# PSUM accumulators for the vector engine's prompt convolutions, a new bank assignment before the mean, and the sample convolution moved wholly to GpSimd

A Trainium2 kernel in raw Bass, reviewed for correctness before it was run.

## The reference

~~~python
import math
import jax, jax.numpy as jnp
from jax import lax
import numpy as np
D_MODEL = 1024
BATCH = 1
SEQ = 256
DEPTH = 1
DEC_BATCH = 8
DEC_SEQ = 8
PAST_LEN = 2048
PAGE_SIZE = 128
D_CONF = D_MODEL
CONF_KERNEL = 31
D_SSM = D_MODEL
SSM_HEAD_DIM = 64
SSM_HEADS = D_SSM // SSM_HEAD_DIM
SSM_GROUPS = 2
SSM_HPG = SSM_HEADS // SSM_GROUPS
SSM_STATE = 128
SSM_CONV = 4
SSD_CHUNK = 128
XBC_DIM = D_SSM + 2 * SSM_GROUPS * SSM_STATE
D_MIX = D_CONF + D_SSM
IN_COLS = 2 * D_CONF + D_SSM + XBC_DIM + SSM_HEADS
MOE_GROUPS = 4
EXPERTS_PER_GROUP = 8
N_EXPERTS = MOE_GROUPS * EXPERTS_PER_GROUP
TOP_K_INNER = 2
D_EXPERT = D_MODEL // 2
EPS = 1e-6
kernel_name = 'hymba_conformer_ssd_hmoe_step'
def rmsnorm(x, g):
    xf = x.astype(jnp.float32)
    y = xf * lax.rsqrt(jnp.mean(xf * xf, axis=-1, keepdims=True) + EPS)
    return (y * g.astype(jnp.float32)).astype(x.dtype)
def layernorm(x, g, b):
    xf = x.astype(jnp.float32)
    mu = jnp.mean(xf, axis=-1, keepdims=True)
    xc = xf - mu
    y = xc * lax.rsqrt(jnp.mean(xc * xc, axis=-1, keepdims=True) + EPS)
    return (y * g.astype(jnp.float32) + b.astype(jnp.float32)).astype(x.dtype)
def causal_dwconv(buf, u, w, b):
    full = jnp.concatenate([buf.astype(u.dtype), u], axis=1)
    out = lax.conv_general_dilated(full, w[:, None, :].astype(u.dtype), window_strides=(1,),
                                   padding='VALID', dimension_numbers=('NWC', 'WIO', 'NWC'),
                                   feature_group_count=u.shape[-1])
    new_buf = full[:, full.shape[1] - (w.shape[0] - 1):]
    return out + b.astype(u.dtype), new_buf
def ssd_scan(x, dt, a, b_in, c_in, h0, chunk):
    bt, L = x.shape[0], x.shape[1]
    nc = L // chunk
    f32 = jnp.float32
    def chunked(t):
        return t.astype(f32).reshape((bt, nc, chunk) + t.shape[2:])
    xc, dtc, bc, cc = chunked(x), chunked(dt), chunked(b_in), chunked(c_in)
    acum = jnp.cumsum(dtc * a.astype(f32), axis=2)
    xdt = xc * dtc[..., None]
    causal = jnp.tril(jnp.ones((chunk, chunk), dtype=bool))[None, None, :, :, None, None]
    seg = acum[:, :, :, None] - acum[:, :, None, :]
    decay = jnp.exp(jnp.where(causal, seg, -jnp.inf))
    cb = jnp.einsum('bcign,bcjgn->bcijg', cc, bc)
    y_diag = jnp.einsum('bcijg,bcijgr,bcjgrp->bcigrp', cb, decay, xdt)
    decay_to_end = jnp.exp(acum[:, :, -1:] - acum)
    states = jnp.einsum('bcjgn,bcjgr,bcjgrp->bcgrpn', bc, decay_to_end, xdt)
    chunk_decay = jnp.exp(acum[:, :, -1])
    def step(h, inp):
        s, d = inp
        return d[..., None, None] * h + s, h
    h_last, h_prev = lax.scan(step, h0.astype(f32),
                              (jnp.moveaxis(states, 1, 0), jnp.moveaxis(chunk_decay, 1, 0)))
    h_prev = jnp.moveaxis(h_prev, 0, 1)
    y_off = jnp.einsum('bcign,bcigr,bcgrpn->bcigrp', cc, jnp.exp(acum), h_prev)
    y = (y_diag + y_off).reshape(x.shape)
    return y.astype(x.dtype), h_last.astype(h0.dtype)
def mixer(h, conf_buf, ssm_buf, ssm_h, w_in, conf_dw_w, conf_dw_b, conf_ln_g, conf_ln_b,
          ssm_conv_w, ssm_conv_b, dt_bias, a_log, d_skip, ssm_norm_g, w_out):
    bt, L, _ = h.shape
    proj = jnp.einsum('bld,de->ble', h, w_in.astype(h.dtype))
    i1, i2, i3, i4 = D_CONF, 2 * D_CONF, 2 * D_CONF + D_SSM, 2 * D_CONF + D_SSM + XBC_DIM
    u_a, u_b, z, xbc, dt_raw = proj[..., :i1], proj[..., i1:i2], proj[..., i2:i3], proj[..., i3:i4], proj[..., i4:]
    u = u_a * jax.nn.sigmoid(u_b)
    v, conf_buf_new = causal_dwconv(conf_buf, u, conf_dw_w, conf_dw_b)
    v = jax.nn.silu(layernorm(v, conf_ln_g, conf_ln_b))
    xbc_c, ssm_buf_new = causal_dwconv(ssm_buf, xbc, ssm_conv_w, ssm_conv_b)
    xbc_c = jax.nn.silu(xbc_c)
    xs = xbc_c[..., :D_SSM].reshape(bt, L, SSM_GROUPS, SSM_HPG, SSM_HEAD_DIM)
    bs = xbc_c[..., D_SSM:D_SSM + SSM_GROUPS * SSM_STATE].reshape(bt, L, SSM_GROUPS, SSM_STATE)
    cs = xbc_c[..., D_SSM + SSM_GROUPS * SSM_STATE:].reshape(bt, L, SSM_GROUPS, SSM_STATE)
    dt = jax.nn.softplus(dt_raw.astype(jnp.float32) + dt_bias.astype(jnp.float32))
    dt = dt.reshape(bt, L, SSM_GROUPS, SSM_HPG)
    a = -jnp.exp(a_log.astype(jnp.float32)).reshape(SSM_GROUPS, SSM_HPG)
    h0 = ssm_h.reshape(bt, SSM_GROUPS, SSM_HPG, SSM_HEAD_DIM, SSM_STATE)
    chunk = math.gcd(L, SSD_CHUNK)
    y, h_new = ssd_scan(xs, dt, a, bs, cs, h0, chunk)
    y = y + d_skip.astype(y.dtype).reshape(SSM_GROUPS, SSM_HPG, 1) * xs
    yz = (y.reshape(bt, L, D_SSM) * jax.nn.silu(z)).reshape(bt, L, SSM_GROUPS, D_SSM // SSM_GROUPS)
    yz = rmsnorm(yz, jnp.ones((D_SSM // SSM_GROUPS,), jnp.float32)).reshape(bt, L, D_SSM)
    y_ssm = yz * ssm_norm_g.astype(yz.dtype)
    out = jnp.einsum('ble,ed->bld', jnp.concatenate([v, y_ssm], axis=-1), w_out.astype(h.dtype))
    h_new = h_new.reshape(bt, SSM_HEADS, SSM_HEAD_DIM, SSM_STATE)
    return out, conf_buf_new, ssm_buf_new, h_new
def hier_moe(h, rg_w, rg_b, re_w, re_b, w_gate, w_up, w_down):
    shp = h.shape
    t = h.reshape(-1, shp[-1])
    tf = t.astype(jnp.float32)
    lg = tf @ rg_w.astype(jnp.float32) + rg_b.astype(jnp.float32)
    pg = jax.nn.softmax(lg, axis=-1)
    grp = jnp.argmax(lg, axis=-1)
    g1 = jnp.take_along_axis(pg, grp[:, None], axis=-1)
    le_all = jnp.einsum('td,gde->tge', tf, re_w.astype(jnp.float32)) + re_b.astype(jnp.float32)
    le = jnp.take_along_axis(le_all, grp[:, None, None], axis=1)[:, 0]
    top_v, top_i = lax.top_k(le, TOP_K_INNER)
    g2 = jax.nn.softmax(top_v, axis=-1)
    eid = grp[:, None] * EXPERTS_PER_GROUP + top_i
    combine = jnp.sum(jax.nn.one_hot(eid, N_EXPERTS, dtype=jnp.float32) * (g1 * g2)[..., None], axis=1)
    combine = combine.astype(t.dtype)
    acc = jnp.zeros_like(t)
    for e in range(N_EXPERTS):
        hid = jax.nn.silu(t @ w_gate[e].astype(t.dtype)) * (t @ w_up[e].astype(t.dtype))
        acc = acc + combine[:, e:e + 1] * (hid @ w_down[e].astype(t.dtype))
    return acc.reshape(shp)
def setup_inputs(seed: int = 0) -> dict:
    key = jax.random.key(seed)
    ks = jax.random.split(key, 32)
    n = jax.random.normal
    f = jnp.float32
    dt0 = jnp.exp(jax.random.uniform(ks[10], (DEPTH, SSM_HEADS), f, math.log(1e-3), math.log(1e-1)))
    return {
        'x_prompt': n(ks[0], (BATCH, SEQ, D_MODEL), f),
        'x_sample': n(ks[1], (DEC_BATCH, DEC_SEQ, D_MODEL), f),
        'state_conf_conv': n(ks[2], (DEPTH, DEC_BATCH, CONF_KERNEL - 1, D_CONF), f),
        'state_ssm_conv': n(ks[3], (DEPTH, DEC_BATCH, SSM_CONV - 1, XBC_DIM), f),
        'state_ssm': 0.5 * n(ks[4], (DEPTH, DEC_BATCH, SSM_HEADS, SSM_HEAD_DIM, SSM_STATE), f),
        'ln_mix': 1.0 + 0.02 * n(ks[5], (DEPTH, D_MODEL), f),
        'w_in': n(ks[6], (DEPTH, D_MODEL, IN_COLS), f) * D_MODEL ** -0.5,
        'conf_dw_w': n(ks[7], (DEPTH, CONF_KERNEL, D_CONF), f) * CONF_KERNEL ** -0.5,
        'conf_dw_b': 0.02 * n(ks[8], (DEPTH, D_CONF), f),
        'conf_ln_g': 1.0 + 0.02 * n(ks[9], (DEPTH, D_CONF), f),
        'conf_ln_b': 0.02 * n(ks[11], (DEPTH, D_CONF), f),
        'ssm_conv_w': n(ks[12], (DEPTH, SSM_CONV, XBC_DIM), f) * SSM_CONV ** -0.5,
        'ssm_conv_b': 0.02 * n(ks[13], (DEPTH, XBC_DIM), f),
        'ssm_dt_bias': dt0 + jnp.log(-jnp.expm1(-dt0)),
        'ssm_a_log': jnp.log(jax.random.uniform(ks[14], (DEPTH, SSM_HEADS), f, 1.0, 16.0)),
        'ssm_d': 1.0 + 0.1 * n(ks[15], (DEPTH, SSM_HEADS), f),
        'ssm_norm_g': 1.0 + 0.02 * n(ks[16], (DEPTH, D_SSM), f),
        'w_out': n(ks[17], (DEPTH, D_MIX, D_MODEL), f) * D_MIX ** -0.5,
        'ln_ffn': 1.0 + 0.02 * n(ks[18], (DEPTH, D_MODEL), f),
        'router_group_w': n(ks[19], (DEPTH, D_MODEL, MOE_GROUPS), f) * D_MODEL ** -0.5,
        'router_group_b': 0.01 * n(ks[20], (DEPTH, MOE_GROUPS), f),
        'router_expert_w': n(ks[21], (DEPTH, MOE_GROUPS, D_MODEL, EXPERTS_PER_GROUP), f) * D_MODEL ** -0.5,
        'router_expert_b': 0.01 * n(ks[22], (DEPTH, MOE_GROUPS, EXPERTS_PER_GROUP), f),
        'expert_w_gate': n(ks[23], (DEPTH, N_EXPERTS, D_MODEL, D_EXPERT), f) * D_MODEL ** -0.5,
        'expert_w_up': n(ks[24], (DEPTH, N_EXPERTS, D_MODEL, D_EXPERT), f) * D_MODEL ** -0.5,
        'expert_w_down': n(ks[25], (DEPTH, N_EXPERTS, D_EXPERT, D_MODEL), f) * D_EXPERT ** -0.5,
        'ln_final': 1.0 + 0.02 * n(ks[26], (D_MODEL,), f),
    }
def reference(x_prompt, x_sample, state_conf_conv, state_ssm_conv, state_ssm,
              ln_mix, w_in, conf_dw_w, conf_dw_b, conf_ln_g, conf_ln_b,
              ssm_conv_w, ssm_conv_b, ssm_dt_bias, ssm_a_log, ssm_d, ssm_norm_g, w_out,
              ln_ffn, router_group_w, router_group_b, router_expert_w, router_expert_b,
              expert_w_gate, expert_w_up, expert_w_down, ln_final):
    bp = x_prompt.shape[0]
    xp, xs = x_prompt, x_sample
    pc, ps, ph, sc, ss, sh = [], [], [], [], [], []
    for l in range(DEPTH):
        lw = (w_in[l], conf_dw_w[l], conf_dw_b[l], conf_ln_g[l], conf_ln_b[l],
              ssm_conv_w[l], ssm_conv_b[l], ssm_dt_bias[l], ssm_a_log[l], ssm_d[l], ssm_norm_g[l], w_out[l])
        mw = (router_group_w[l], router_group_b[l], router_expert_w[l], router_expert_b[l],
              expert_w_gate[l], expert_w_up[l], expert_w_down[l])
        zc = jnp.zeros((bp, CONF_KERNEL - 1, D_CONF), xp.dtype)
        zs = jnp.zeros((bp, SSM_CONV - 1, XBC_DIM), xp.dtype)
        zh = jnp.zeros((bp, SSM_HEADS, SSM_HEAD_DIM, SSM_STATE), state_ssm.dtype)
        mp, c1, c2, c3 = mixer(rmsnorm(xp, ln_mix[l]), zc, zs, zh, *lw)
        xp = xp + mp
        xp = xp + hier_moe(rmsnorm(xp, ln_ffn[l]), *mw)
        msm, d1, d2, d3 = mixer(rmsnorm(xs, ln_mix[l]), state_conf_conv[l], state_ssm_conv[l], state_ssm[l], *lw)
        xs = xs + msm
        xs = xs + hier_moe(rmsnorm(xs, ln_ffn[l]), *mw)
        pc.append(c1); ps.append(c2); ph.append(c3)
        sc.append(d1); ss.append(d2); sh.append(d3)
    y_prompt = rmsnorm(xp, ln_final)
    y_sample = rmsnorm(xs, ln_final)
    return (y_prompt, y_sample, jnp.stack(pc), jnp.stack(ps), jnp.stack(ph),
            jnp.stack(sc), jnp.stack(ss), jnp.stack(sh))
_drawn_inputs = setup_inputs
def setup_inputs(seed=0):
    import zlib
    import numpy as np
    out = dict(_drawn_inputs(seed))
    spreads = {}
    factors = {'conf_ln_g': 12.785,
     'conf_ln_b': 12.994,
     'ssm_norm_g': 9.822,
     'router_group_b': 24.202,
     'router_expert_b': 20.039,
     'ln_final': 7.836,
     'ln_ffn': 5.954}
    for name, (base, spread) in spreads.items():
        noise = np.random.default_rng([zlib.crc32(name.encode()), seed]).standard_normal(out[name].shape)
        drawn = base * np.exp(spread * noise) if base else spread * noise
        out[name] = __import__('jax').numpy.asarray(drawn.astype(out[name].dtype))
    for name, factor in factors.items():
        out[name] = (out[name] * factor).astype(out[name].dtype)
    return out
~~~

## The kernel before

This version passed the check below.

Parts that the change does not touch are left out, as marked.

~~~python
from contextlib import ExitStack
import concourse.bass as bass
from concourse import mybir
ALU = mybir.AluOpType
ACT = mybir.ActivationFunctionType
AX = mybir.AxisListType
F32 = mybir.dt.float32
I32 = mybir.dt.int32
P = 128
D = 1024
KD = D // P
TP = 256
NB, TB = 8, 8
TS = NB * TB
T = TP + TS
TILES = [(0, 128), (128, 128), (256, 64)]
NC = D // P
KW = 31
HIST = KW - 1
SW = 4
SH = SW - 1
H, HD, NS, G = 16, 64, 128, 2
XBC = D + 2 * G * NS
XC_N = XBC // P
C_UA, C_UB, C_Z, C_X, C_DT = 0, D, 2 * D, 3 * D, 3 * D + XBC
SEQ_W = HIST + TB
U_W = HIST + TP + NB * SEQ_W
XSEQ_W = SH + TB
X_W = SH + TP + NB * XSEQ_W
EPS = 1e-6
NE, EG, NG = 32, 8, 4
FE = 512
CAP = 64
MAXPASS = T // CAP
NC_POOL = 6
BIG = 8192.0
R = 6
UNIT = 4096
UNITS = ["ub0", "ua0", "ub1", "ua1", "x0", "x1", "x2", "z0", "z1", "o0", "o1", "o2", "o3"]
N_MIX = len(UNITS)
R_DWB, R_LNG, R_LNB, R_NG, N_PAR = KW, KW + 1, KW + 2, KW + 3, KW + 4
def bank_jobs():
    jobs = [(("xt", r, q), "dve") for r in range(3) for q in range(2)]
    for c in range(NC):
        jobs += [(("in", "b", c), "act")]
        if c == 0:
            jobs += [(("par",), "act"), (("spar",), "act")]
            jobs += [(("cst", h, q), "act") for h in range(2) for q in range(2)]
        jobs += [(("in", "a", c), "act")]
    jobs += [(("in", "dt", 0), "act")]
    for c in range(XC_N):
        jobs += [(("in", "x", c), "act")]
        if c == 0:
            jobs += [(("dtT",), "act")]
        if c == 1:
            jobs += [(("ut", q), "act") for q in range(2)] + [(("us", q), "act") for q in range(2)]
    for c in range(NC):
        jobs += [(("in", "z", c), "act")]
        if c == 1:
            jobs += [(("xtail", q), "act") for q in range(3)] + [(("xs", q), "act") for q in range(3)]
    jobs += [(("mean",), "dve")]
    for r in range(3):
        jobs += [(("xT", r, q), "dve") for q in range(2)] + [(("bT", r), "dve")]
# ... lines 64 to 67 left out
        if r > 0:
            jobs += [(("eb", r, q), "act") for q in range(2 if r < 2 else 1)]
        if r == 1:
            jobs += [(("hpT", q), "act") for q in range(2)]
        if r == 1:
            jobs += [(("yo", q), "dve") for q in range(2)]
        if r < 2:
            jobs += [((kind, r, q), "act" if r == 0 else "dve") for kind in ("yd", "st") for q in range(2)]
    jobs += [(("yds",), "dve")]
    jobs += [(("h0T", 0, q), "act") for q in range(2)]
    for c in range(NC):
        if c + 1 < NC:
            jobs += [(("h0T", c + 1, q), "act") for q in range(2)]
        jobs += [(("sts", c, q), "dve") for q in range(2)]
        jobs += [(("yos", c), "dve")]
    jobs += [(("rms",), "act")]
    jobs += [(("rms1",), "act")]
    jobs += [(("out", r, q), "dve") for r in range(2) for q in range(2)] + [(("outs",), "dve")]
    jobs += [(("h2", r, q), "dve") for r in range(3) for q in range(2)]
    jobs += [(("lg",), "dve"), (("rank",), "dve"), (("slots",), "dve")]
    return jobs
JOBS = bank_jobs()
J = {name: n for n, (name, _) in enumerate(JOBS)}
RANK = {}
for _who in ("act", "dve"):
    for _i, _n in enumerate([n for n, (_, who) in enumerate(JOBS) if who == _who]):
        RANK[_n] = _i
def build(nc, A, O):
    hn_dram = nc.dram_tensor("hn_scratch", (T, D), F32).ap()
    ye_dram = nc.dram_tensor("ye_scratch", (T * 4, D // 2), F32).ap()
    with ExitStack() as ctx:
        def sb(name, shape, dt=F32):
            return ctx.enter_context(nc.sbuf_tensor(name, shape, dt))
        sems = {}
        def S(name):
            if name not in sems:
                sems[name] = ctx.enter_context(nc.semaphore("s_" + name))
            return sems[name]
        bank = [ctx.enter_context(nc.psum_tensor(f"bank{i}", [P, 512], F32)) for i in range(8)]
        ring = sb("ring", [P, R, UNIT])
        xt = sb("xt", [P, 3, D])
        xtf = xt[:, :, :].rearrange("p r d -> p (r d)")
        ra = sb("region_a", [P, NC * U_W + KD * T])
        rb = sb("region_b", [P, XC_N * X_W])
        zz = sb("zz", [P, NC, T])
        vv = sb("vv", [P, NC, T])
        xc = sb("xc", [P, XC_N, T])
        yt = sb("yt", [P, NC, T])
        flat = lambda t: t[:, :, :].rearrange("p c t -> p (c t)")
        zf, vf, xcf, yf = flat(zz), flat(vv), flat(xc), flat(yt)
        ident = sb("ident", [P, P])
        tri = sb("tri", [P, P])
        later = sb("later", [P, P])
        before = sb("before", [P, P])
        trib = sb("trib", [TS, TS])
        laterb = sb("laterb", [TS, TS])
        ones = sb("ones", [P, P])
        bmask = sb("bmask", [TS, NB])
        par = sb("par", [P, NC, N_PAR])
        spar = sb("spar", [P, XC_N, SW + 1])
        lnmix = sb("lnmix", [P, KD])
# ... lines 129 to 131 left out
        dsk = sb("dsk", [P, NC])
        xs = sb("xs", [P, XC_N, TS])
        ssq = sb("ssq", [P, 8])
        rst = sb("rst", [P, 8])
# ... lines 136 to 140 left out
        u = ra[:, 0:NC * U_W].rearrange("p (c t) -> p c t", c=NC)
        u_seq = u[:, :, HIST + TP:].rearrange("p c (b w) -> p c b w", b=NB)
        ht = ra[:, NC * U_W:].rearrange("p (k t) -> p k t", k=KD)
        xb = rb[:, :].rearrange("p (c t) -> p c t", c=XC_N)
        xb_seq = xb[:, :, SH + TP:].rearrange("p c (b w) -> p c b w", b=NB)
        pst, sst, sstate = yf[0:N_PAR, 0:D], zf[0:SW + 1, 0:XBC], vf[0:NB * SH, 0:XBC]
        cstate = [xcf[0:4 * HIST, D * h:D * h + D] for h in range(2)]
        sig = [yf[:, D + T * b:D + T * b + T] for b in range(2)]
        uac = [yf[:, D + 2 * T + T * b:D + 2 * T + T * b + T] for b in range(1)]
        usc = vv[:, :, TP:T]
        tmp = xtf[:, 0:XC_N * TS]
        xs_rows = xtf[0:TS, 768:768 + XBC]
        wdt = xtf[:, 2304:2304 + KD * H].rearrange("p (k h) -> p k h", k=KD)
        uac.append(xtf[:, 2432:2432 + T])
        ut_rows, us_rows = xcf[0:HIST, 0:D], xcf[0:TS, D:2 * D]
        xtail_rows = yf[0:SH, 0:XBC]
        dtr = yf[0:H, 1600:1600 + T]
# ... lines 158 to 186 left out
        def moe(n):
            at[0] += n
            assert at[0] <= NC * U_W + KD * T
            return ra[:, at[0] - n:at[0]]
        r3 = lambda t: t.rearrange("p (r n) -> p r n", r=3)
        lg = r3(moe(3 * 36))
        e1, e2, aa, pos = (r3(moe(3 * NE)) for _ in range(4))
# ... lines 194 to 204 left out
        gcur = [moe(1).bitcast(I32) for _ in range(2)]
        scur = [moe(1).bitcast(I32) for _ in range(2)]
        mcount = moe(1).bitcast(I32)
        sel0 = r3(moe(3 * CAP))
        wait_word = moe(6)
        M_SSUM, M_G1, M_M1, M_M2, M_E, M_R, M_W1, M_W2, M_S1, M_S2, M_T = range(11)
        def toks(r):
            return slice(TILES[r][0], TILES[r][0] + TILES[r][1])
        def bc(ap, shape):
            return ap.to_broadcast(shape)
        def wait(eng, sem, value):
            if isinstance(value, int) and value <= 0:
                return
            eng.wait_ge(sem, value)
        def wait_apart(eng, sem, value):
            eng.wait_ge(S("ident"), 1)
            eng.wait_ge(sem, value)
        filled = S("filled")
        free = {"act": S("act_read"), "dve": S("dve_read")}
        def take(pe, *name):
            n = J[name]
            if n >= 8:
                pe.wait_ge(free[JOBS[n - 8][1]], RANK[n - 8] + 1)
            return bank[n % 8]
        def got(eng, *name):
            eng.wait_ge(filled, J[name] + 1)
            return bank[J[name] % 8]
        def read_of(name):
            n = J[name]
            return free[JOBS[n][1]], RANK[n] + 1
        def after_read(eng, *name):
            eng.wait_ge(*read_of(name))
        ring_in = [S(f"ring_in{s}") for s in range(R)]
        def landed(eng, unit):
            n = UNITS.index(unit)
            eng.wait_ge(ring_in[n % R], 16 * (n // R + 1))
            return ring[:, n % R, :]
        slot_pre = [len([n for n in range(N_MIX) if n % R == s]) for s in range(R)]
        u_slot = [(N_MIX + m) % R for m in range(R)]
        ctx.enter_context(nc.allow_non_contiguous_dma(reason="small parameters and state rows"))
        block = ctx.enter_context(nc.Block())
        w_in = A["w_in"][0].rearrange("(p k) c -> p k c", k=KD)
        w_out = A["w_out"][0].rearrange("(c p) n -> p c n", p=P)
        def expert_src(m, e):
            w = [A["expert_w_gate"], A["expert_w_up"], A["expert_w_down"]][m % 3]
            v = w[0, bass.ds(e, 1)].rearrange("e a b -> (e a) b")
            return v.rearrange("(p k) f -> p (k f)", p=P)
        @block.sync
        def _(sp_):
            def load_x(r, sem):
                t0, n = TILES[r]
                src = A["x_prompt"][0, t0:t0 + n, :] if r < 2 else A["x_sample"].rearrange("b t d -> (b t) d")
                sp_.dma_start(xt[0:n, r, :], src).then_inc(sem, 16)
            for r in range(3):
                load_x(r, S(f"x_in{r}"))
            sp_.dma_start(lnmix[:, :], A["ln_mix"].rearrange("a (p k) -> (a p) k", k=KD)).then_inc(S("mix_in"), 16)
            last = {"ub0": ("in", "a", 3), "ua0": ("in", "a", 3), "ub1": ("in", "a", 7), "ua1": ("in", "a", 7),
                    "x0": ("in", "x", 3), "x1": ("in", "x", 7), "x2": ("in", "x", 11),
                    "z0": ("in", "z", 3), "z1": ("in", "z", 7)}
            col = {"ub": C_UB, "ua": C_UA, "x": C_X, "z": C_Z}
            def slot_free(n):
                if n >= R:
# ... lines 267 to 269 left out
                    elif old[0] == "o":
                        sp_.wait_ge(S("wo_used"), int(old[1]) + 1)
                    else:
                        sp_.wait_ge(filled, J[last[old]] + 1)
            for n, unit in enumerate(UNITS):
                slot_free(n)
                kind, i = unit[:-1], int(unit[-1])
                if kind == "o":
                    dst, src = ring[:, n % R, :].rearrange("p (c n) -> p c n", c=4), w_out[:, 4 * i:4 * i + 4, :]
                else:
                    c0 = col[kind] + 512 * i
                    dst, src = ring[:, n % R, :].rearrange("p (k c) -> p k c", k=KD), w_in[:, :, c0:c0 + 512]
                sp_.dma_start(dst, src).then_inc(ring_in[n % R], 16)
                if n == 1:
                    ld = lambda dst, src: sp_.dma_start(dst, src).then_inc(S("par_in"), 16)
                    ld(pst[0:KW, :], A["conf_dw_w"][0])
                    for row, name in ((R_DWB, "conf_dw_b"), (R_LNG, "conf_ln_g"), (R_LNB, "conf_ln_b"),
                                      (R_NG, "ssm_norm_g")):
                        ld(pst[row:row + 1, :], A[name])
# ... lines 289 to 319 left out
            def expert_unit(i, m):
                b = m // 3
                sp_.wait_ge(S("gu_done") if m % 3 < 2 else S("dn_done"), 2 * i + b - 1)
                sp_.dma_start(ring[:, u_slot[m], :], expert_src(m, 2 * i + b)).then_inc(ring_in[u_slot[m]], 16)
            with sp_.Fori(1, NE // 2 - 1) as i:
# ... lines 325 to 342 left out
            for r, (t0, n) in enumerate(TILES):
                sp_.wait_ge(S("y_final"), r + 1)
                dst = O["y_prompt"][0, t0:t0 + n, :] if r < 2 else O["y_sample"].rearrange("b t d -> (b t) d")
                sp_.dma_start(dst, xt[0:n, r, :]).then_inc(S("y_out"), 16)
            sp_.wait_ge(S("y_out"), 48)
            sp_.wait_ge(S("hp_out"), 16)
        @block.gpsimd
        def _(pool):
# ... lines 351 to 363 left out
            link(pool.memset(xb[:, :, 0:SH], 0.0))
            sel = lambda o, pat, op, fill, base, cm: pool.affine_select(
                out=o, in_=o, compare_op=op, fill=fill, base=base, pattern=pat, channel_multiplier=cm)
            sel(ident[:, :], [[-1, P]], ALU.not_equal, 1.0, 0, 1).then_inc(S("ident"), 1)
            sel(tri[:, :], [[1, P]], ALU.is_ge, 0.0, 0, -1)
            sel(later[:, :], [[1, P]], ALU.is_ge, 1.0, 0, -1)
            sel(before[:, :], [[-1, P]], ALU.is_ge, 1.0, 0, 1)
            sel(trib[:, :], [[1, TS]], ALU.is_ge, 0.0, 0, -1)
            link(sel(laterb[:, :], [[-1, TS]], ALU.is_gt, 0.0, 0, 1))
            for m in (trib, laterb):
                v = m[:, :].rearrange("p (b i) -> p b i", b=NB)
                link(sel(v, [[-TB, NB], [0, TB]], ALU.is_ge, 0.0, 0, 1))
                link(sel(v, [[TB, NB], [0, TB]], ALU.is_ge, 0.0, TB - 1, -1))
            link(sel(bmask[:, :], [[-TB, NB]], ALU.is_ge, 0.0, 0, 1))
            link(sel(bmask[:, :], [[TB, NB]], ALU.is_ge, 0.0, TB - 1, -1))
            pool.memset(dtk[:, :, :], 0.0).then_inc(S("consts"), 1)
            for c in range(NC):
                b = c % 2
                after_read(pool, "in", "a", c)
                pool.tensor_tensor(u[:, c, HIST:HIST + TP], uac[b][:, 0:TP], sig[b][:, 0:TP], ALU.mult)
                link(pool.tensor_tensor(usc[:, c, :], uac[b][:, TP:T], sig[b][:, TP:T], ALU.mult))
                pool.tensor_copy(u_seq[:, c, :, HIST:], usc[:, c, :].rearrange("p (b t) -> p b t", b=NB))\
                    .then_inc(S("glu"), 1)
            pool.wait_ge(S("glu"), NC)
            pool.wait_ge(*read_of(("cst", 1, 1)))
            w4 = lambda w, k, n: bc(w[:, 0:n, k:k + 1].unsqueeze(3), [P, n, NB, TB])
            acc = vv[:, 0:NC_POOL, TP:T].rearrange("p c (b t) -> p c b t", b=NB)
            tmp4 = tmp[:, 0:NC_POOL * TS].rearrange("p (c b t) -> p c b t", c=NC_POOL, b=NB)
            pool.wait_ge(filled, J[("us", 1)] + 1)
            link(pool.tensor_tensor(acc, u_seq[:, 0:NC_POOL, :, 0:TB], w4(par, 0, NC_POOL), ALU.mult))
            link(pool.tensor_tensor(acc, acc, w4(par, R_DWB, NC_POOL), ALU.add))
            for k in range(1, KW):
                link(pool.tensor_tensor(tmp4, u_seq[:, 0:NC_POOL, :, k:k + TB], w4(par, k, NC_POOL), ALU.mult))
                ins = pool.tensor_tensor(acc, acc, tmp4, ALU.add)
                if k < KW - 1:
                    link(ins)
                else:
                    ins.then_inc(S("conv_s"), 1)
            pool.wait_ge(S("conv_s"), 1)
            after_read(pool, "in", "x", XC_N - 1)
            link(pool.tensor_copy(xb_seq[:, :, :, SH:], xs[:, :, :].rearrange("p c (b t) -> p c b t", b=NB)))
            acc = xc[:, :, TP:T].rearrange("p c (b t) -> p c b t", b=NB)
            tmp4 = tmp.rearrange("p (c b t) -> p c b t", c=XC_N, b=NB)
            pool.wait_ge(S("u_out"), 16 * (1 + NB))
            link(pool.tensor_tensor(acc, xb_seq[:, :, :, 0:TB], w4(spar, 0, XC_N), ALU.mult))
            link(pool.tensor_tensor(acc, acc, w4(spar, SW, XC_N), ALU.add))
            for k in range(1, SW):
                link(pool.tensor_tensor(tmp4, xb_seq[:, :, :, k:k + TB], w4(spar, k, XC_N), ALU.mult))
                ins = pool.tensor_tensor(acc, acc, tmp4, ALU.add)
                if k < SW - 1:
                    link(ins)
                else:
                    ins.then_inc(S("xconv_s"), 1)
            pool.wait_ge(S("xconv_s"), 1)
            pool.wait_ge(S("x_out"), 16 * (1 + SH))
            for r, (t0, n) in enumerate(TILES):
                sg = seg if r < 2 else segs
                pool.wait_ge(S("dte"), r + 1)
                after_read(pool, "xT", r, 1)
# ... lines 423 to 461 left out
            def gather_dma(b):
                pool.indirect_dma_start(gat[b], None, hn_dram[:, :],
                                        bass.IndirectOffsetOnAxis(ap=gcur[b][0:CAP, 0:1], axis=0),
                                        bounds_check=T - 1, oob_is_err=False).then_inc(S(f"gath{b}"), 16)
            def scatter_dma(b, sem):
                pool.indirect_dma_start(ye_dram[:, :], bass.IndirectOffsetOnAxis(ap=scur[b][:, 0:1], axis=0),
                                        yo[b], None, bounds_check=4 * T - 1, oob_is_err=False)\
                    .then_inc(sem, 16)
            pool.tensor_copy(gcur[1], gidx[:, 1:2]).then_inc(S("cur"), 1)
            pool.wait_ge(S("cur"), 1)
# ... lines 472 to 516 left out
        def _(pe):
# ... lines 518 to 535 left out
            def parameters_T():
                pe.wait_ge(S("par_in"), 16 * 10)
                pt = take(pe, "par")
                for c in range(NC):
                    ins = pe.transpose(pt[:, N_PAR * c:N_PAR * (c + 1)], pst[:, P * c:P * c + P],
# ... lines 541 to 547 left out
                for h in range(2):
                    for q in range(2):
                        pt = take(pe, "cst", h, q)
                        for c in range(4):
                            cc = 4 * q + c
# ... lines 553 to 560 left out
            pe.wait_ge(S("wdt_in"), 16)
            project(("in", "dt", 0), None, 0)
            for c in range(XC_N):
                project(("in", "x", c), f"x{c // 4}", c % 4)
# ... lines 565 to 570 left out
                if c == 1:
                    pe.wait_ge(S("glu"), NC)
                    for q in range(2):
                        pt = take(pe, "ut", q)
                        for k in range(4):
                            ins = pe.transpose(pt[0:HIST, P * k:P * k + P], u[:, 4 * q + k, TP:TP + HIST],
                                               ident[:, :])
                        ins.then_inc(filled, 1)
                    for q in range(2):
                        pt = take(pe, "us", q)
                        for k in range(4):
                            ins = pe.transpose(pt[0:TS, P * k:P * k + P], usc[:, 4 * q + k, :], ident[:, :])
                        ins.then_inc(filled, 1)
            for c in range(NC):
                project(("in", "z", c), f"z{c // 4}", c % 4)
                if c == 1:
                    after_read(pe, "in", "x", XC_N - 1)
                    for q in range(3):
                        pt = take(pe, "xtail", q)
                        for k in range(4):
                            ins = pe.transpose(pt[0:SH, P * k:P * k + P], xb[:, 4 * q + k, TP:TP + SH], ident[:, :])
                        ins.then_inc(filled, 1)
                    for q in range(3):
                        pt = take(pe, "xs", q)
                        for k in range(4):
                            ins = pe.transpose(pt[0:TS, P * k:P * k + P], xs[:, 4 * q + k, :], ident[:, :])
                        ins.then_inc(filled, 1)
            pe.wait_ge(S("conv"), NC)
            pe.wait_ge(S("conv_s"), 1)
            pe.wait_ge(S("conv_s2"), 1)
            pt = take(pe, "mean")
            for c in range(NC):
                ins = pe.matmul(pt[:, 0:T], ones[:, :], vv[:, c, :], start=c == 0, stop=c == NC - 1)
            ins.then_inc(filled, 1)
            pe.wait_ge(S("xact"), 1)
            for r, (t0, n) in enumerate(TILES):
                m_tri, m_later = (tri, later) if r < 2 else (trib, laterb)
                tt = toks(r)
                for q in range(2):
                    pt = take(pe, "xT", r, q)
                    for k in range(4):
                        ins = pe.transpose(pt[0:n, P * k:P * k + P], xc[:, 4 * q + k, tt], ident[:, :])
                    ins.then_inc(filled, 1)
                pt = take(pe, "bT", r)
                for g in range(G):
                    ins = pe.transpose(pt[0:n, P * g:P * g + P], xc[:, NC + g, tt], ident[:, :])
                ins.then_inc(filled, 1)
                pe.wait_ge(S("dta"), 1)
                pt = take(pe, "acum", r)
                pe.matmul(pt[0:n, 0:H], m_tri[0:n, 0:n], dta[0:n, r, :], start=True, stop=True)
                pe.matmul(pt[0:n, H:2 * H], m_later[0:n, 0:n], dta[0:n, r, :], start=True, stop=True)\
# ... lines 622 to 639 left out
                if r > 0:
                    per = 4 if r < 2 else 8
                    for q in range(NC // per):
                        pt = take(pe, "eb", r, q)
# ... lines 644 to 780 left out
            after_read(pe, "slots")
            pe.wait_ge(free["act"], len([1 for _, who in JOBS if who == "act"]))
            def tokens_T(b):
                for k in range(KD):
# ... lines 785 to 812 left out
            tokens_T(0).then_inc(S("xg_T"), 1)
            def expert(i, b, last=False):
                e = 2 * i + b
                m = [u_slot[3 * b + j] for j in range(3)]
# ... lines 817 to 844 left out
            with pe.If(over > CAP):
                pe.wait_ge(S("xgt"), NE + 1)
                pe.wait_ge(S("yo"), NE)
                with pe.Fori(0, MAXPASS - 1) as q:
                    pe.wait_ge(S("sl_osel"), q + 1)
                    slot_values(bank[0]).then_inc(S("sl_slots"), 1)
                    wait_apart(pe, S("sl_idx"), q + 1)
                    with pe.Fori(0, NE) as e:
# ... lines 853 to 864 left out
        def _(act):
# ... lines 866 to 871 left out
            act.activation(rst[:, 0:3], ssq[:, 0:3], ACT.Sqrt, scale=1.0 / D, bias=ssq[:, 7:8]).then_inc(S("rt"), 1)
            ld = lambda dst, src: act.dma_start(dst, src).then_inc(S("ssm_in"), 16)
            row = lambda name, n: A[name][0:1, :].to_broadcast([P, n])
            ld(dtb[:, :], row("ssm_dt_bias", H))
# ... lines 876 to 912 left out
            act.activation(dtr, pt[0:H, 0:T], ACT.Copy).then_inc(free["act"], 1)
            def rows_out(dst, pt, q):
                act.activation(dst[:, 512 * q:512 * q + 512], pt[0:dst.shape[0], :], ACT.Copy)\
                    .then_inc(free["act"], 1)
            for c in range(XC_N):
                pt = got(act, "in", "x", c)
                act.activation(xb[:, c, SH:SH + TP], pt[:, 0:TP], ACT.Copy)
                act.activation(xs[:, c, :], pt[:, TP:T], ACT.Copy).then_inc(free["act"], 1)
                if c == 0:
                    pt = got(act, "dtT")
# ... lines 923 to 926 left out
                if c == 1:
# ... lines 928 to 933 left out
                    for b in range(NB):
                        act.dma_start(O["new_conf_conv_sample"][0, b, HIST - TB:HIST, :],
                                      us_rows[TB * b:TB * b + TB, :]).then_inc(S("u_out"), 16)
            for c in range(NC):
                pt = got(act, "in", "z", c)
# ... lines 939 to 959 left out
            act.wait_ge(S("x_out"), 16 * (1 + SH))
            act.activation(yt[:, :, :], vv[:, :, :], ACT.Square).then_inc(S("vsq"), 1)
            c4 = lambda t: t[:, :].rearrange("p (c i) -> p c i", c=4)
            for r, (t0, n) in enumerate(TILES):
# ... lines 964 to 1029 left out
            def expert(i, b):
                e = 2 * i + b
                act.wait_ge(S("gu_done"), e + 1)
                wait(act, S("hid"), e - 1)
                act.activation(sil[b], bank[b][0:CAP, :], ACT.Silu).then_inc(S("sil"), 1)
                act.wait_ge(S("hid_T"), e + 1)
                wait(act, S("dn_done"), e - 1)
                act.activation(hidt[b], bank[4 + b][:, 0:4 * CAP].rearrange("p (k s) -> p k s", k=4), ACT.Copy)\
                    .then_inc(S("hidt"), 1)
            for b in range(2):
# ... lines 1040 to 1044 left out
            with act.If(over > CAP):
                with act.Fori(0, MAXPASS - 1) as q:
                    with act.Fori(0, NE) as e:
                        n = q * NE + e
                        act.wait_ge(S("sl_gu"), n + 1)
                        act.activation(sil[0], bank[0][0:CAP, :], ACT.Silu).then_inc(S("sl_sil"), 1)
                        act.wait_ge(S("sl_hT"), n + 1)
                        act.activation(hidt[0], bank[4][:, 0:4 * CAP].rearrange("p (k s) -> p k s", k=4), ACT.Copy)\
                            .then_inc(S("sl_hidt"), 1)
            for r, (t0, n) in enumerate(TILES):
# ... lines 1055 to 1063 left out
        def _(dve):
            own = [0]
            def link(ins):
                own[0] += 1
                ins.then_inc(S("dve_own"), 1)
                dve.wait_ge(S("dve_own"), own[0])
            tt_ = lambda out, a, b, op: dve.tensor_tensor(out, a, b, op)
            stt = lambda out, a, s_, b, op0, op1: dve.scalar_tensor_tensor(out=out, in0=a, scalar=s_, in1=b,
                                                                           op0=op0, op1=op1)
            dve.wait_ge(S("rt"), 1)
            link(dve.reciprocal(rst[:, 3:6], rst[:, 0:3]))
            for r, (t0, n) in enumerate(TILES):
                dve.tensor_scalar(xt[0:n, r, :], xt[0:n, r, :], rst[0:n, 3 + r:4 + r], None, ALU.mult)\
                    .then_inc(S("xn"), 1)
            dve.wait_ge(S("mix_in"), 16)
            for r, (t0, n) in enumerate(TILES):
                for q in range(2):
                    pt = got(dve, "xt", r, q)
                    v = pt[:, :].rearrange("p (k t) -> p k t", k=4)[:, :, 0:n]
                    tt_(ht[:, 4 * q:4 * q + 4, toks(r)], v,
                        bc(lnmix[:, 4 * q:4 * q + 4].unsqueeze(2), [P, 4, n]), ALU.mult).then_inc(free["dve"], 1)
            def conv(src, dst, w, bias_row, taps, chunks, ready, sem, step):
                n = 0
                for c0 in range(0, chunks, 2):
                    ready(c0 + 1)
                    for k in range(taps):
                        for c in (c0, c0 + 1):
                            v, o = src[:, c, k:k + TP], dst[:, c, 0:TP]
                            if k == 0:
                                ins = dve.tensor_scalar(o, v, w[:, c, 0:1], w[:, c, bias_row:bias_row + 1],
                                                        ALU.mult, ALU.add)
                            else:
                                dve.wait_ge(step, n if k == taps - 1 and c > c0 else n - 1)
                                ins = stt(o, v, w[:, c, k:k + 1], o, ALU.mult, ALU.add)
                            if k < taps - 1:
                                ins.then_inc(step, 1)
                                n += 1
                            else:
                                ins.then_inc(sem, 1)
            after_read(dve, "par")
            conv(u, vv, par, R_DWB, KW, NC, lambda c: dve.wait_ge(S("glu"), c + 1), S("conv"), S("tap"))
            after_read(dve, "dtT")
            dve.wait_ge(S("ssm_in"), 16 * 5)
            dve.wait_ge(S("consts"), 1)
            link(tt_(dtk[:, :, :], dtk[:, :, :], bc(dtb[:, :].unsqueeze(1), [P, 3, H]), ALU.add))
            d48 = dtk[:, :, :].rearrange("p r h -> p (r h)")
            stt(sp[:, 0, :], d48, -1.0, d48, ALU.mult, ALU.max).then_inc(S("dt_abs"), 1)
            dve.wait_ge(S("u_out"), 16 * (1 + NB))
            conv(xb, xc, spar, SW, SW, XC_N, lambda c: after_read(dve, "in", "x", c), S("xconv"), S("xtap"))
            seqs = lambda t, c: t[:, c, TP:T].rearrange("p (b t) -> p b t", b=NB)
            def conv_seqs(src, dst, w, bias_row, taps, chunks, sem, step):
                n = 0
                for k in range(taps):
                    for c in chunks:
                        v, o = src[:, c, :, k:k + TB], seqs(dst, c)
                        if k == 0:
                            ins = dve.tensor_scalar(o, v, w[:, c, 0:1], w[:, c, bias_row:bias_row + 1],
                                                    ALU.mult, ALU.add)
                        else:
                            dve.wait_ge(step, n - len(chunks) + 1)
                            ins = stt(o, v, w[:, c, k:k + 1], o, ALU.mult, ALU.add)
                        ins.then_inc(step, 1)
                        n += 1
                dve.wait_ge(step, n)
                dve.sem_inc(sem, 1)
            dve.wait_ge(filled, J[("us", 1)] + 1)
            after_read(dve, "cst", 1, 1)
            conv_seqs(u_seq, vv, par, R_DWB, KW, range(NC_POOL, NC), S("conv_s2"), S("stap"))
            dve.wait_ge(S("dt_exp"), 1)
            link(dve.tensor_scalar(sp[:, 2, :], sp[:, 1, :], 2.0, None, ALU.add))
            link(dve.reciprocal(sp[:, 2, :], sp[:, 2, :]))
            link(tt_(sp[:, 1, :], sp[:, 1, :], sp[:, 2, :], ALU.mult))
            link(tt_(sp[:, 2, :], sp[:, 1, :], sp[:, 1, :], ALU.mult))
            link(dve.tensor_scalar(sp[:, 3, :], sp[:, 2, :], 1.0 / 17, None, ALU.mult))
            for k in (15, 13, 11, 9, 7, 5, 3):
                link(stt(sp[:, 3, :], sp[:, 3, :], 1.0 / k, sp[:, 2, :], ALU.add, ALU.mult))
            link(stt(sp[:, 3, :], sp[:, 3, :], 1.0, sp[:, 1, :], ALU.add, ALU.mult))
            link(dve.tensor_scalar(sp[:, 4, :], d48, 0.0, None, ALU.max))
            link(stt(d48, sp[:, 3, :], 2.0, sp[:, 4, :], ALU.mult, ALU.add))
            stt(dta[:, :, :], dtk[:, :, :], -1.0, bc(alog[:, :].unsqueeze(1), [P, 3, H]), ALU.mult, ALU.mult)\
                .then_inc(S("dta"), 1)
            pt = got(dve, "mean")
            stt(vv[:, :, :], bc(pt[:, 0:T].unsqueeze(1), [P, NC, T]), -1.0 / D, vv[:, :, :], ALU.mult, ALU.add)\
                .then_inc(free["dve"], 1)
            after_read(dve, "mean")
            dve.sem_inc(S("v_mean"), 1)
            for r, (t0, n) in enumerate(TILES):
                sg, m_tri = (seg, tri) if r < 2 else (segs, trib)
                for q in range(2):
                    pt = got(dve, "xT", r, q)
# ... lines 1154 to 1158 left out
                pt = got(dve, "acum", r)
                dve.tensor_scalar(na[0:n, :], pt[0:n, 0:2 * H], -1.0, None, ALU.mult).then_inc(free["dve"], 1)
                pt = got(dve, "cb", r)
                tt_(cbm[0:n, :, 0:n], pt[0:n, 0:2 * P].rearrange("p (g i) -> p g i", g=G)[:, :, 0:n],
# ... lines 1163 to 1176 left out
                if r == 0:
                    after_read(dve, "var")
                    link(dve.reciprocal(yt[:, 0, :], yt[:, 0, :]))
                    tt_(vv[:, :, :], vv[:, :, :], bc(yt[:, 0:1, :], [P, NC, T]), ALU.mult).then_inc(S("v_norm"), 1)
                c4 = lambda t: t[:, :].rearrange("p (c i) -> p c i", c=4)
                if r == 1:
                    after_read(dve, "eb", 1, 1)
# ... lines 1184 to 1205 left out
            pt = got(dve, "yds")
            dve.tensor_copy(yt[:, :, TP:T], pt[:, :].rearrange("p (c i) -> p c i", c=NC)).then_inc(free["dve"], 1)
            after_read(dve, "yds")
            after_read(dve, "eb", 2, 0)
            for c in range(NC):
# ... lines 1211 to 1221 left out
                if c >= 1:
                    dve.wait_ge(S("dve_own"), own[0])
                tt_(ebs[:, c, :], ebs[:, c, :], pt[:, 0:TS], ALU.mult).then_inc(free["dve"], 1)
                after_read(dve, "yos", c)
                ins = tt_(yt[:, c, TP:T], yt[:, c, TP:T], ebs[:, c, :], ALU.add)
# ... lines 1227 to 1353 left out
            def expert(i, b):
                e = 2 * i + b
                dve.wait_ge(S("sil"), e + 1)
                wait(dve, S("hid_T"), e - 1)
                tt_(hid[b], sil[b], bank[b][CAP:P, :], ALU.mult).then_inc(S("hid"), 1)
                dve.wait_ge(S("xg_T"), e + 2)
                wait(dve, S("gu_done"), e)
# ... lines 1361 to 1371 left out
            with dve.If(over > CAP):
                dve.wait_ge(S("scat0"), 16 * NE // 2)
                with dve.Fori(0, MAXPASS - 1) as q:
# ... lines 1375 to 1380 left out
                    dve.wait_ge(S("sl_slots"), q + 1)
                    slot_indices(bank[0]).then_inc(S("sl_idx"), 1)
                    wait_apart(dve, S("sl_idx"), q + 1)
                    with dve.Fori(0, NE) as e:
# ... lines 1385 to 1387 left out
                        dve.wait_ge(S("sl_sil"), n + 1)
                        tt_(hid[0], sil[0], bank[0][CAP:P, :], ALU.mult).then_inc(S("sl_hid"), 1)
                        dve.wait_ge(S("sl_dn"), n + 1)
                        dve.tensor_scalar(yo[0], bank[6][:, :], wsl[:, bass.ds(e, 1)], None, ALU.mult)\
# ... lines 1392 to 1410 left out
_INS = ["x_prompt", "x_sample", "state_conf_conv", "state_ssm_conv", "state_ssm", "ln_mix", "w_in", "conf_dw_w",
# ... lines 1412 to 1414 left out
_OUTS = [("y_prompt", (1, TP, D)), ("y_sample", (NB, TB, D)), ("new_conf_conv_prompt", (1, 1, HIST, D)),
# ... lines 1416 to 1418 left out
def kernel(**inputs):
# ... lines 1420 to 1424 left out
    for name in _INS:
        a = _np.ascontiguousarray(inputs[name])
        arrays[f"in_{name}"] = a
        ins[name] = nc.dram_tensor(f"in_{name}", a.shape, mybir.dt.from_np(a.dtype), kind="ExternalInput").ap()
    for name, shape in _OUTS:
        outs[name] = nc.dram_tensor(f"out_{name}", shape, F32, kind="ExternalOutput").ap()
# ... lines 1431 to 1434 left out
~~~

## The change

The change keeps the running sums of the two prompt convolutions in PSUM banks 6 and 7, so each tap after the first reads PSUM and only the last tap writes SBUF. To free those two banks, all PE jobs before `mean` rotate over banks 0 to 5, and the jobs from `mean` onward use all eight. The sample-sequence Conformer convolution, formerly split between GpSimd and the vector engine, now runs on GpSimd for all eight chunks, which removes `conv_seqs` and `conv_s2`.

~~~diff
--- before.py
+++ after.py
@@ -31,9 +31,8 @@
 NE, EG, NG = 32, 8, 4
 FE = 512
 CAP = 64
 MAXPASS = T // CAP
-NC_POOL = 6
 BIG = 8192.0
 R = 6
 UNIT = 4096
 UNITS = ["ub0", "ua0", "ub1", "ua1", "x0", "x1", "x2", "z0", "z1", "o0", "o1", "o2", "o3"]
@@ -87,8 +86,18 @@
     jobs += [(("lg",), "dve"), (("rank",), "dve"), (("slots",), "dve")]
     return jobs
 JOBS = bank_jobs()
 J = {name: n for n, (name, _) in enumerate(JOBS)}
+N_CONV = J[("mean",)]
+def bank_table():
+    banks, prev, last = [], [], {}
+    for n in range(len(JOBS)):
+        b = n % 6 if n < N_CONV else (n - N_CONV) % 8
+        banks.append(b)
+        prev.append(last.get(b))
+        last[b] = n
+    return banks, prev
+BANK, PREV = bank_table()
 RANK = {}
 for _who in ("act", "dve"):
     for _i, _n in enumerate([n for n, (_, who) in enumerate(JOBS) if who == _who]):
         RANK[_n] = _i
@@ -222,14 +231,14 @@
         filled = S("filled")
         free = {"act": S("act_read"), "dve": S("dve_read")}
         def take(pe, *name):
             n = J[name]
-            if n >= 8:
-                pe.wait_ge(free[JOBS[n - 8][1]], RANK[n - 8] + 1)
-            return bank[n % 8]
+            if PREV[n] is not None:
+                pe.wait_ge(free[JOBS[PREV[n]][1]], RANK[PREV[n]] + 1)
+            return bank[BANK[n]]
         def got(eng, *name):
             eng.wait_ge(filled, J[name] + 1)
-            return bank[J[name] % 8]
+            return bank[BANK[J[name]]]
         def read_of(name):
             n = J[name]
             return free[JOBS[n][1]], RANK[n] + 1
         def after_read(eng, *name):
@@ -386,15 +395,15 @@
                     .then_inc(S("glu"), 1)
             pool.wait_ge(S("glu"), NC)
             pool.wait_ge(*read_of(("cst", 1, 1)))
             w4 = lambda w, k, n: bc(w[:, 0:n, k:k + 1].unsqueeze(3), [P, n, NB, TB])
-            acc = vv[:, 0:NC_POOL, TP:T].rearrange("p c (b t) -> p c b t", b=NB)
-            tmp4 = tmp[:, 0:NC_POOL * TS].rearrange("p (c b t) -> p c b t", c=NC_POOL, b=NB)
+            acc = vv[:, 0:NC, TP:T].rearrange("p c (b t) -> p c b t", b=NB)
+            tmp4 = tmp[:, 0:NC * TS].rearrange("p (c b t) -> p c b t", c=NC, b=NB)
             pool.wait_ge(filled, J[("us", 1)] + 1)
-            link(pool.tensor_tensor(acc, u_seq[:, 0:NC_POOL, :, 0:TB], w4(par, 0, NC_POOL), ALU.mult))
-            link(pool.tensor_tensor(acc, acc, w4(par, R_DWB, NC_POOL), ALU.add))
+            link(pool.tensor_tensor(acc, u_seq[:, 0:NC, :, 0:TB], w4(par, 0, NC), ALU.mult))
+            link(pool.tensor_tensor(acc, acc, w4(par, R_DWB, NC), ALU.add))
             for k in range(1, KW):
-                link(pool.tensor_tensor(tmp4, u_seq[:, 0:NC_POOL, :, k:k + TB], w4(par, k, NC_POOL), ALU.mult))
+                link(pool.tensor_tensor(tmp4, u_seq[:, 0:NC, :, k:k + TB], w4(par, k, NC), ALU.mult))
                 ins = pool.tensor_tensor(acc, acc, tmp4, ALU.add)
                 if k < KW - 1:
                     link(ins)
                 else:
@@ -596,9 +605,8 @@
                             ins = pe.transpose(pt[0:TS, P * k:P * k + P], xs[:, 4 * q + k, :], ident[:, :])
                         ins.then_inc(filled, 1)
             pe.wait_ge(S("conv"), NC)
             pe.wait_ge(S("conv_s"), 1)
-            pe.wait_ge(S("conv_s2"), 1)
             pt = take(pe, "mean")
             for c in range(NC):
                 ins = pe.matmul(pt[:, 0:T], ones[:, :], vv[:, c, :], start=c == 0, stop=c == NC - 1)
             ins.then_inc(filled, 1)
@@ -1087,15 +1095,16 @@
                 for c0 in range(0, chunks, 2):
                     ready(c0 + 1)
                     for k in range(taps):
                         for c in (c0, c0 + 1):
-                            v, o = src[:, c, k:k + TP], dst[:, c, 0:TP]
+                            v, acc = src[:, c, k:k + TP], bank[6 + c % 2][:, 0:TP]
+                            o = acc if k < taps - 1 else dst[:, c, 0:TP]
                             if k == 0:
                                 ins = dve.tensor_scalar(o, v, w[:, c, 0:1], w[:, c, bias_row:bias_row + 1],
                                                         ALU.mult, ALU.add)
                             else:
                                 dve.wait_ge(step, n if k == taps - 1 and c > c0 else n - 1)
-                                ins = stt(o, v, w[:, c, k:k + 1], o, ALU.mult, ALU.add)
+                                ins = stt(o, v, w[:, c, k:k + 1], acc, ALU.mult, ALU.add)
                             if k < taps - 1:
                                 ins.then_inc(step, 1)
                                 n += 1
                             else:
@@ -1109,27 +1118,8 @@
             d48 = dtk[:, :, :].rearrange("p r h -> p (r h)")
             stt(sp[:, 0, :], d48, -1.0, d48, ALU.mult, ALU.max).then_inc(S("dt_abs"), 1)
             dve.wait_ge(S("u_out"), 16 * (1 + NB))
             conv(xb, xc, spar, SW, SW, XC_N, lambda c: after_read(dve, "in", "x", c), S("xconv"), S("xtap"))
-            seqs = lambda t, c: t[:, c, TP:T].rearrange("p (b t) -> p b t", b=NB)
-            def conv_seqs(src, dst, w, bias_row, taps, chunks, sem, step):
-                n = 0
-                for k in range(taps):
-                    for c in chunks:
-                        v, o = src[:, c, :, k:k + TB], seqs(dst, c)
-                        if k == 0:
-                            ins = dve.tensor_scalar(o, v, w[:, c, 0:1], w[:, c, bias_row:bias_row + 1],
-                                                    ALU.mult, ALU.add)
-                        else:
-                            dve.wait_ge(step, n - len(chunks) + 1)
-                            ins = stt(o, v, w[:, c, k:k + 1], o, ALU.mult, ALU.add)
-                        ins.then_inc(step, 1)
-                        n += 1
-                dve.wait_ge(step, n)
-                dve.sem_inc(sem, 1)
-            dve.wait_ge(filled, J[("us", 1)] + 1)
-            after_read(dve, "cst", 1, 1)
-            conv_seqs(u_seq, vv, par, R_DWB, KW, range(NC_POOL, NC), S("conv_s2"), S("stap"))
             dve.wait_ge(S("dt_exp"), 1)
             link(dve.tensor_scalar(sp[:, 2, :], sp[:, 1, :], 2.0, None, ALU.add))
             link(dve.reciprocal(sp[:, 2, :], sp[:, 2, :]))
             link(tt_(sp[:, 1, :], sp[:, 1, :], sp[:, 2, :], ALU.mult))
~~~

## The check

The check is the build for the chip, then a run in the instruction-level simulator with its race detector on. The run must end, and the outputs must be finite and agree with the reference within bounds. The ways it can end:

A. it passes
B. a data race: two accesses to the same memory (SBUF, PSUM or DRAM) that nothing orders, a PSUM bank conflict among them
C. a semaphore race: a wait that different increments can meet, or an increment or clear that is not ordered with a wait and can change what the wait sees
D. deadlock or hang: instructions wait on each other for ever, whether the build finds the cycle, the simulator stops, or the run times out
E. NaN or inf turns up in an output or on the way
F. wrong values: finite, but they differ from the reference by more than the check allows
G. a read of memory that was never written or still holds another tile's data, or an access out of bounds
H. the build refuses the kernel: no space, an operand or instruction that the hardware rules do not allow, or a check of the builder such as low-precision accumulation
I. the chip stops the program with an error

## The review, before the run

**Bank table.** Counting `bank_jobs()` gives xt 0–5, `in b 0` 6, par 7, spar 8, cst 9–12, `in a 0` 13, the other b/a pairs 14–27, and dt 28. Then come x0 29, dtT 30, x1 31, ut/us 32–35, x2–x11 36–45, z0/z1 46–47, xtail/xs 48–53, z2–z7 54–59 and mean 60. So `N_CONV` is 60.

Jobs 60–65 take banks 0–5, and their `PREV` is 54–59. Jobs 66 and 67 take banks 6 and 7 with `PREV` None, and job 68 waits for job 60. `take` and `got` both use `BANK`. `RANK` and `filled` count jobs, not banks, so they are unchanged.

**Banks 6 and 7, DVE against PE.** Jobs 66 and 67 have no release wait, so another edge must order them. PE passes `pe.wait_ge(S("xact"), 1)` before the first `xT`, job 61. `xact` marks the activated `xc`, which needs all twelve last taps of the second convolution. The last taps of c=10 and c=11 are the final readers of the two banks. The producer of `xact` is in omitted lines, but a correct `xc` already needed that edge. Before job 60, PE writes and ACT reads stay in banks 0–5, so no bank conflict is seen.

**Deadlock from six banks.** Each early job now needs the read of job n-6.
- Jobs 12–27 wait on ACT reads about three chunks back. Those reads need GpSimd's `consts` and older `glu` steps.
- Job 35 waits on x0, 36 on dtT, and 48–53 on x8–x11, z0 and z1.
- Jobs 60–65 wait on z2–z7.

None of these reads needs a later PE job. DVE is not asked for a bank release between the xt jobs and `mean`.

**Tap waits.** For middle taps, `n - 1` covers the previous tap of the same chunk. On the last tap c0 does not increment `step`, so c0+1 waits for `n`, which is its own previous tap. The read-after-write on the accumulator is therefore covered, as it was when the sum lived in `dst`.

**Accumulator reuse between pairs, the least trusted place.** The last tap of c0 reads bank 6 and increments only `sem`. Two DVE instructions later, the first tap of c0+2 overwrites bank 6. `ready(c0 + 1)` waits on `glu` or on an ACT read, not on that last tap. The old code wrote a fresh `dst` chunk here, so the hazard is new.

It is a write after a read on one in-order engine. The Trainium skill's VectorE page describes the pipe draining between operations and warns about stale reads after writes, which is the opposite direction. The write-after-write is covered by the last tap's wait on tap `taps - 2`.

The passing kernel already relies on in-order completion. ACT reads a bank for `xb` and then for `xs`, and only the second read releases it. Under that order the earlier read finishes before the later write completes. A detector that demanded a semaphore here would report B.

**Operands.** `stt` has one PSUM tensor input, an SBUF source and an fp32 PSUM or SBUF output, and 256 columns fit a bank. The PSUM page's limit of one PSUM tensor input for VectorE is met. Tap 0 writes the accumulator before any read. No matmul accumulates onto these bytes without a start.

**GpSimd with eight chunks.** `tmp` needs 8·64 = 512 of its 768 columns, below `xs_rows` at 768. `acc` overwrites all of `usc` after `filled` reaches `us 1`. `par` and the history are covered by the read of `cst 1 1`. Every step is linked, and the last one raises `conv_s`. PE waits for it before `mean`, so dropping `conv_s2` leaves no unordered sample chunk.

**DVE waits dropped.** The removed `us` and `cst` waits are implied by the earlier `u_out` wait. ACT raises `u_out` after the us reads, which follow its cst reads.

**Aliases and numerics.** The vector engine's convolutions first write `vv` and `xc` later in their own order than before, so staging data held there is no less safe. The tap order is unchanged, and GpSimd does the same fp32 products and sums. Columns 256–511 of banks 6 and 7 stay unwritten until PE uses them. The visible readers read only what PE wrote.

Chances: A 0.70, B 0.18, C 0.02, D 0.03, E 0.02, F 0.02, G 0.02, H 0.01, I 0.00.

Forecast: A

## The result

The version failed with a data race.

~~~text
RaceCondition: Single-core race (core 0)
WRITE(bank6) without proper synchronization with prior op READ(bank6) which is DVE instruction #71, but this WRITE is only synchronized with DVE instructions through #70.
Prior Instruction I-2949 : DVE TensorScalarPtr wait:S[s_tap]>=59 out=[dt.float32@vv_set:[[2560, 128], [1, 256]]] in=[dt.float32@region_a_set+30:[[7280, 128], [1, 256]], dt.float32@par_set+30:[[280, 128], [1, 1]], dt.float32@bank6_set:[[512, 128], [1, 256]]] op0=AluOpType.mult reverse0=False op1=AluOpType.add reverse1=False apply_transpose=False is_tensor_scalar_addr=False is_scalar_tensor_tensor=True is_tensor_tensor_scan=False negate_second_output=False  update:S[s_conv]++1
Current Instruction I-2953 : DVE TensorScalarPtr wait:S[s_glu]>=4 out=[dt.float32@bank6_set:[[512, 128], [1, 256]]] in=[dt.float32@region_a_set+1180:[[7280, 128], [1, 256]], dt.float32@par_set+70:[[280, 128], [1, 1]], dt.float32@par_set+101:[[280, 128], [1, 1]]] op0=AluOpType.mult reverse0=False op1=AluOpType.add reverse1=False apply_transpose=False is_tensor_scalar_addr=False is_scalar_tensor_tensor=False is_tensor_tensor_scan=False negate_second_output=False  update:S[s_tap]++1
~~~

## The repair

A later version passed the same check. Against the failing version:

~~~diff
--- before.py
+++ after.py
@@ -1093,18 +1093,19 @@
             def conv(src, dst, w, bias_row, taps, chunks, ready, sem, step):
                 n = 0
                 for c0 in range(0, chunks, 2):
                     ready(c0 + 1)
                     for k in range(taps):
                         for c in (c0, c0 + 1):
                             v, acc = src[:, c, k:k + TP], bank[6 + c % 2][:, 0:TP]
                             o = acc if k < taps - 1 else dst[:, c, 0:TP]
                             if k == 0:
+                                wait(dve, sem, c - 1)
                                 ins = dve.tensor_scalar(o, v, w[:, c, 0:1], w[:, c, bias_row:bias_row + 1],
                                                         ALU.mult, ALU.add)
                             else:
                                 dve.wait_ge(step, n if k == taps - 1 and c > c0 else n - 1)
                                 ins = stt(o, v, w[:, c, k:k + 1], acc, ALU.mult, ALU.add)
                             if k < taps - 1:
                                 ins.then_inc(step, 1)
                                 n += 1
                             else:
@@ -1112,18 +1113,19 @@
             after_read(dve, "par")
             conv(u, vv, par, R_DWB, KW, NC, lambda c: dve.wait_ge(S("glu"), c + 1), S("conv"), S("tap"))
             after_read(dve, "dtT")
             dve.wait_ge(S("ssm_in"), 16 * 5)
             dve.wait_ge(S("consts"), 1)
             link(tt_(dtk[:, :, :], dtk[:, :, :], bc(dtb[:, :].unsqueeze(1), [P, 3, H]), ALU.add))
             d48 = dtk[:, :, :].rearrange("p r h -> p (r h)")
             stt(sp[:, 0, :], d48, -1.0, d48, ALU.mult, ALU.max).then_inc(S("dt_abs"), 1)
             dve.wait_ge(S("u_out"), 16 * (1 + NB))
+            dve.wait_ge(S("conv"), NC)
             conv(xb, xc, spar, SW, SW, XC_N, lambda c: after_read(dve, "in", "x", c), S("xconv"), S("xtap"))
             dve.wait_ge(S("dt_exp"), 1)
             link(dve.tensor_scalar(sp[:, 2, :], sp[:, 1, :], 2.0, None, ALU.add))
             link(dve.reciprocal(sp[:, 2, :], sp[:, 2, :]))
             link(tt_(sp[:, 1, :], sp[:, 1, :], sp[:, 2, :], ALU.mult))
             link(tt_(sp[:, 2, :], sp[:, 1, :], sp[:, 1, :], ALU.mult))
             link(dve.tensor_scalar(sp[:, 3, :], sp[:, 2, :], 1.0 / 17, None, ALU.mult))
             for k in (15, 13, 11, 9, 7, 5, 3):
                 link(stt(sp[:, 3, :], sp[:, 3, :], 1.0 / k, sp[:, 2, :], ALU.add, ALU.mult))
~~~

## Which parts matter

Each of these was run through the same check:

- only the part of the repair at lines 1102 to 1102 (from `ins = dve.tensor_scalar(o, v, w[:, c, 0:1], w[:, c, bias_row:bias_row `) of the failing version: passed the check
- only the part of the repair at lines 1121 to 1121 (from `conv(xb, xc, spar, SW, SW, XC_N, lambda c: after_read(dve, "in", "x", `) of the failing version: failed with a data race, as before

## Why

The fault is the first tap of every chunk pair after the first one. The change makes all chunks of one parity share an accumulator: `v, acc = src[:, c, k:k + TP], bank[6 + c % 2][:, 0:TP]`. The first tap of chunk c therefore writes the bank that the last tap of chunk c-2 reads, and no wait that covers that read lies between the two.

The addresses in the message identify both instructions. `U_W` is 30 + 256 + 8·38 = 590 and `N_PAR` is 35.

- The prior instruction reads `region_a_set+30` and `par_set+30`, writes `vv_set` and updates `s_conv`. It is the last tap, k = 30, of chunk 0.
- The current instruction reads `region_a_set+1180` (2·590), `par_set+70` (2·35) and `par_set+101` (70 + `R_DWB` = 31). It is the first tap, k = 0, of chunk 2.

The instruction numbers fit as well. Before the convolution, DVE issues one reciprocal, three `xn` scalings and six `ht` products, which makes ten. The first pair then has 2·30 taps that raise `s_tap`, which are #11 to #70.

Chunk 0's last tap is #71 and waits for `s_tap` ≥ 59, as printed. Chunk 1's last tap is #72 and waits for 60. That 60th increment belongs to #70, so DVE is synchronised "through #70".

The next instruction is #73, chunk 2's first tap, and it waits only for `s_glu` ≥ 4, which GpSimd raises. #71 announces its end on `s_conv`, but DVE does not wait on `s_conv` before #73. The read of bank 6 by #71 and the write by #73 are a write after a read that no semaphore orders.

Chunk 3's first tap has the same gap on bank 7, and so do the later pairs. In the second convolution `ready` waits on an ACT read, so the gap is there too. The tool stopped at the first case, so these follow from the code only.

The line that removes the fault is `wait(dve, sem, c - 1)` in the `k == 0` branch. For c = 0 and 1 the value is -1 and 0, and `wait` returns without waiting. For c = 2 it waits for one last tap, which is chunk 0's. For c = 3 it waits for two, the second being chunk 1's. In general it waits for the last taps of chunks 0 to c-2, and chunk c-2 is the last reader of the bank. In the second convolution `sem` is `xconv`, so the same line serves there.

This is a real ordering on completion and does not merely hide the report. It cannot deadlock, because the awaited taps come earlier on the same queue. This line alone passed the check.

The other added line, `dve.wait_ge(S("conv"), NC)` before the second call, is not needed for the check. Alone it left the race as before, because the reported race lies inside the first call. It covers the hand-over of banks 6 and 7 from the first convolution's chunks 6 and 7 to the second's chunks 0 and 1.

That hand-over passed without it. The likely reason is the `link(tt_(dtk[:, :, :], ...))` between the two calls. DVE waits there for an instruction issued after those last taps, and the tool counts synchronisation "through" an instruction number. No run isolates that reason.

The bank table, the GpSimd sample convolution and the dropped `conv_s2` have no part in the message, and the repair leaves them alone.

## On a chip

Probably only the checker objects: the read is two instructions older than the write on one strictly in-order queue, and the Trainium skill's "VectorE: DVE Perf Modes" page describes a pipe drain after each operation, though it adds that a next operation that is not held starts earlier, and it reports stale data between operations for a read after a write. No page measures a write after a read between two VectorE instructions without a wait, and no run on a chip is shown, so harm is unlikely but not excluded.

## The review in hindsight

The review found the exact place, called it the least trusted, and said that a detector demanding a semaphore there "would report B". It still chose A at 0.70.

The step that went wrong is the use made of a true observation: "The passing kernel already relies on in-order completion. ACT reads a bank for `xb` and then for `xs`, and only the second read releases it." In that case another engine waits for the later ACT instruction, and that wait also covers the earlier one on the same engine. Here no wait on the last tap, or on any later DVE instruction, stands before the new write. The precedent was taken to cover having no wait at all.

The code offered a closer precedent. In the GpSimd tap loop the product into `tmp4` is already linked, and the sum that reads `tmp4` is linked as well, before the next product overwrites it. That second wait covers a same-engine write after a read. Counting the last `s_tap` value waited for, 60, against the last taps, which raise only `s_conv`, would have shown that nothing reached them.

## What to carry to other kernels

When separate destination buffers are replaced by one reused accumulator, list each new write after a read, and name the semaphore wait or the explicit drain that covers the last reader, even when both sit on one engine. A read-after-write chain inside a trip need not cover the last reader before the next trip, above all when the last reader raises a different semaphore. A wait on a later compute instruction of an engine can cover earlier ones in this check; program order alone did not here.
